# A change to a kernel

A Trainium2 kernel in raw Bass. Each change is traced through the code before it is run; then its result is given, and at the end why.

## The inputs

From the reference program:

~~~python
D_MODEL = 1024
BATCH = 1
SEQ = 1024
DEPTH = 1
POOL_WINDOWS = (2, 4, 8, 16)
N_POOL_GROUPS = len(POOL_WINDOWS)
POOL_WIDTH = D_MODEL
POOL_GROUP = POOL_WIDTH // N_POOL_GROUPS
HEAD_DIM = 64
N_Q_HEADS = D_MODEL // HEAD_DIM
N_KV_HEADS = 2
GQA_GROUP = N_Q_HEADS // N_KV_HEADS
WINDOW = 128
BLOCK = 128
ROPE_DIM = HEAD_DIM // 4
ROPE_THETA = 500000.0
Q_WIDTH = N_Q_HEADS * HEAD_DIM
KV_WIDTH = N_KV_HEADS * HEAD_DIM
D_FF = 2816
CONV_WIDTH = 3
EPS = 1e-6
IN_WIDTH = POOL_WIDTH + Q_WIDTH + 2 * KV_WIDTH + 2 * D_MODEL
DEPTH_2 = 2
CTX_LEN = 256
GRID_W = 64
Q_BLOCK = 128
ROPE_THETA_2 = 10000.0
NORM_EPS = 1e-6
N_MIXERS = 2
GQA_HEADS = 16
GQA_KV_HEADS = 4
GQA_GROUP_2 = GQA_HEADS // GQA_KV_HEADS
GQA_HEAD_DIM = 64
GQA_WIDTH = GQA_HEADS * GQA_HEAD_DIM
GQA_KV_WIDTH = GQA_KV_HEADS * GQA_HEAD_DIM
GQA_IN_COLS = 2 * GQA_KV_WIDTH + 2 * GQA_WIDTH
GQA_CTX_COLS = 2 * GQA_KV_WIDTH
MLA_HEADS = 16
MLA_NOPE = 64
MLA_ROPE = 32
MLA_V = 64
MLA_Q_LORA = 384
def setup_inputs(seed=0):
    out = dict(first_inputs(seed))
    for name, value in second_inputs(seed + 1).items():
        if name != "x":
            out[name + "_2"] = value
    return out
def setup_inputs(seed=0):
    import zlib
    import numpy as np
    out = dict(_drawn_inputs(seed))
    spreads = {}
    factors = {'b_gate': 2.956,
     'q_norm': 8.0,
     'k_norm': 8.0,
     'sinks': 8.0,
     'conv_b': 4.179,
     'ctx_2': 8.0,
     'c_ctx_2': 4.734,
     'l0_b_mod_2': 8.0,
     'l0_norm_2': 8.0,
     'l0_q_norm_2': 8.0,
     'l0_k_norm_2': 8.0,
     'l1_b_mod_2': 8.0,
     'l1_norm_2': 8.0,
     'l1_kv_a_norm_2': 8.0,
     'l1_q_a_norm_2': 8.0,
     'l1_w_q_b_2': 5.495,
     'l1_q_norm_2': 8.0,
     'l1_k_nope_norm_2': 8.0,
     'l1_k_rope_norm_2': 8.0}
    for name, (base, spread) in spreads.items():
        noise = np.random.default_rng([zlib.crc32(name.encode()), seed]).standard_normal(out[name].shape)
        drawn = base * np.exp(spread * noise) if base else spread * noise
        out[name] = __import__('jax').numpy.asarray(drawn.astype(out[name].dtype))
    for name, factor in factors.items():
        out[name] = (out[name] * factor).astype(out[name].dtype)
    return out
~~~

## The kernel

This version passes the check below. Parts that the changes do not touch are left out, as marked.

~~~python
from contextlib import ExitStack
import numpy as np
import concourse.bass as bass
from concourse import mybir
F32 = mybir.dt.float32
R32 = mybir.dt.float32r
I32 = mybir.dt.int32
ALU = mybir.AluOpType
ACT = mybir.ActivationFunctionType
AX = mybir.AxisListType
P = 128
D = 1024
# ... lines 13 to 59 left out
        self.name, self.array, self.first, self.panels, self.cols, upp = spec
        self.units_of = {"kv": [2, 8], "l0_v": [10, 0], "l1_a": [2, 2, 2, 3, 3, 3], "l1_knv": [0] * 4, "l1_qg": [4, 2] * 8}.get(self.name) or [upp] * self.panels
        self.upp = upp
        self.p0, self.u0 = p0, u0
        self.units = sum(self.units_of)
# ... lines 65 to 70 left out
STREAM = {s.name: s for s in STREAMS}
for _i, _s in enumerate(STREAMS):
    _s.next = STREAMS[_i + 1] if _i + 1 < len(STREAMS) else None
    _s.prev = STREAMS[_i - 1] if _i else None
SPLIT_CREDIT = 2
EVAC_CREDIT = 4
def mixed_program(nc, A, out):
    ctx = ExitStack()
    with ctx:
# ... lines 80 to 91 left out
        w_stage = [base.sb(f"w_stage{s}", [P, 1024]) for s in range(2)]
        w_hi = [base.sb(f"w_hi{s}", [P, 1024], R32) for s in range(2)]
        w_lo = [base.sb(f"w_lo{s}", [P, 1024], R32) for s in range(2)]
# ... lines 95 to 116 left out
        w_loaded = [sem(f"w_loaded{s}") for s in range(2)]
        w_hi_done = sem("w_hi_done")
        w_split = sem("w_split")
        units_done = sem("units_done")
# ... lines 121 to 125 left out
        def end_phase(eng, name, wait=True):
            k = ended[name] = ended.get(name, 0) + 1
            eng.drain().then_inc(pe_phase_end if name == "pe" else phase_end, 1)
            if wait:
                wait_phase(eng, k, name != "pe")
        def wait_phase(eng, k, on_pe=True):
            eng.wait_ge(phase_end, 3 * k)
            if on_pe:
                eng.wait_ge(pe_phase_end, k)
        def pairs(eng, count, body, peel=False):
            if peel:
                body(0, False)
            if count > 1 + peel:
                with eng.Fori(int(peel), count - 1) as i:
                    body(i, False)
            body(count - 1, True)
        def panel_src(st, idx):
            return A[st.array][st.first + idx, :, :]
        def load_next(sp, st, i, last):
            for s in range(2):
                nxt, idx = (st.next, s) if last else (st, i * 2 + 2 + s)
                if nxt is None:
                    return
                sp.wait_ge(w_split, idx + (SPLIT_CREDIT + nxt.p0 - 1))
                sp.dma_start(w_stage[s][:, 0:nxt.cols], panel_src(nxt, idx)).then_inc(w_loaded[s], 16)
        def split_panel(pool, st, s, pair, used, idx):
            pool.wait_ge(w_loaded[s], pair * 16 + 16)
            if used is not None:
                pool.wait_ge(units_done, used)
            z = zero[:, 0:1].to_broadcast([P, st.cols])
            pool.tensor_tensor(w_hi[s][:, 0:st.cols], w_stage[s][:, 0:st.cols], z, ALU.add).then_inc(w_hi_done, 1)
# ... lines 157 to 162 stand in the diff
            def body(i, last):
                for s in range(2):
                    if last and s and norm is not None:
                        for x in range(norm.nch - 1):
                            norm.pool_add(pool, i, s, x)
# ... lines 168 to 174 stand in the diff
                        for x in range(norm.nch - 1 if last and s else 0, norm.nch):
                            norm.pool_add(pool, i, s, x)
            pairs(pool, st.panels // 2, body)
        def ring_sp(sp, st, beside=None):
            def body(i, last):
                if beside is not None:
                    beside(i)
                load_next(sp, st, i, last)
            pairs(sp, st.panels // 2, body)
# ... lines 184 to 189 left out
        def project(pe, st, chunks, HH, HL, banks, kt=KT, ready=None, beside=None, first=None, sums=None, tail=None):
            def product(s, c, k, bank):
                o, n = chunks[c]
                w = slice(k * P, (k + 1) * P)
                return split3(pe, BANK[bank][:, 0:n], w_hi[s][:, w], w_lo[s][:, w], HH[:, k, o:o + n], HL[:, k, o:o + n],
                              k == 0, k == kt - 1)
            def together():
                for s in range(2):
                    pe.wait_ge(w_split, SPLIT_CREDIT + st.p0 + s + 1)
# ... lines 199 to 206 left out
                mm.then_inc(units_done, 1)
                for s in range(2):
                    for c in range(1, len(chunks)):
# ... lines 210 to 213 left out
                        mm.then_inc(units_done, 2 if s and c == 1 else 1)
            def last_k_after():
                held = 3 if kt == 6 else 4
                for u in range(4):
                    if u % 2 == 0:
                        pe.wait_ge(w_split, SPLIT_CREDIT + st.p0 + u // 2 + 1)
# ... lines 220 to 225 left out
                    if u == held - 1:
                        ready(0, kt - 1)
                        for v in range(held):
                            product(v // 2, v % 2, kt - 1, v).then_inc(units_done, 1)
                    if u >= held:
                        for k in range(kt):
                            mm = product(u // 2, u % 2, k, u)
                        mm.then_inc(units_done, 1)
            def body(i, last):
# ... lines 235 to 237 left out
                for s in range(2):
                    pe.wait_ge(w_split, i * 2 + (SPLIT_CREDIT + st.p0 + s + 1))
                    for c, (o, n) in enumerate(chunks):
# ... lines 241 to 248 left out
                        mm.then_inc(units_done, 1)
# ... lines 250 to 252 left out
        def add_residual(dve, st, chunks, banks, gate=None, beside=None, to=None):
            U = 2 * len(chunks)
            dve.wait_ge(unit_evac, EVAC_CREDIT + st.u0)
            def body(i, last):
                for u in range(U):
                    s, c = divmod(u, len(chunks))
                    o, n = chunks[c]
                    dve.wait_ge(units_done, i * U + (st.u0 + u + 1))
# ... lines 261 to 274 left out
        def setup_sp(sp):
# ... lines 276 to 280 left out
            for s in range(2):
                sp.dma_start(w_stage[s][:, :], panel_src(STREAMS[0], s)).then_inc(w_loaded[s], 16)
# ... lines 283 to 290 left out
        def setup_pool(pool):
            pool.sem_inc(w_split, SPLIT_CREDIT)
# ... lines 293 to 327 left out
        norm_sems = [sem(f"norm_{x}") for x in ("squares", "sum", "rsqrt", "scaled", "hi", "lo")]
        norms_before = [0, 0]
        class Norm:
# ... lines 331 to 386 left out
            def dve(self, dve):
                for ci, (o, n) in enumerate(self.chunks):
                    dve.wait_ge(self.rs, 2 * (self.c0 + ci) + 2)
                    def low(k):
                        j = ci * self.kt + k
                        dve.wait_ge(self.hi, self.j0 + j + 1)
                        dve.scalar_tensor_tensor(out=self.HL[:, k, o:o + n], in0=self.T[j % 2][:, 0:n],
                                                 scalar=self.shift(k, ci), in1=self.HH[:, k, o:o + n].bitcast(F32),
                                                 op0=ALU.add, op1=ALU.subtract).then_inc(self.lo, 1)
# ... lines 396 to 409 left out
        class NormAhead:
            def __init__(self, st, chunks, gain, shift, T):
                self.st, self.chunks, self.gain, self.shift = st, chunks, gain, shift
                self.order = [2, 0, 1] if len(chunks) > st.upp else list(range(len(chunks)))
                self.nch = len(chunks)
                self.T = T
                self.sq, self.acc, self.sum, self.rs, self.t, self.hi, self.lo = ahead_sems
# ... lines 417 to 422 left out
            def act_squares(self, act):
                U, upp = 2 * self.nch, self.st.upp
                def square(i, u):
                    s, c = u // self.nch, self.order[u % self.nch]
                    o, n = self.chunks[c]
                    if c < upp:
                        act.wait_ge(unit_evac, i * (2 * upp) + (EVAC_CREDIT + self.st.u0 + s * upp + c + 1))
                    act.wait_ge(self.acc, i * U + (self.a0 + u))
                    act.activation(SQ[u % 2][:, 0:n], X[:, bass.ds(i * 2 + s, 1), o:o + n].rearrange("p o n -> p (o n)"),
                                   ACT.Square).then_inc(self.sq, 1)
                def body(i, last):
                    for u in range(U):
# ... lines 435 to 440 stand in the diff
                if self.a0 == 1:
                    pool.sem_inc(self.acc, 1)
                pool.wait_ge(units_done, self.st.u0)
                pool.memset(ACC[:, :], 0.0).then_inc(self.acc, 1)
            def pool_add(self, pool, i, s, x):
                U = 2 * self.nch
                u, c = s * self.nch + x, self.order[x]
                o, n = self.chunks[c]
                pool.wait_ge(self.sq, i * U + (self.j0 + u + 1))
                pool.wait_ge(self.acc, i * U + (self.a0 + u + 1))
                pool.tensor_tensor(ACC[:, o:o + n], ACC[:, o:o + n], SQ[u % 2][:, 0:n], ALU.add).then_inc(self.acc, 1)
            def pe_sum(self, pe, c):
# ... lines 453 to 456 left out
                pe.matmul(SIDE[c % 2][:, 0:n], ones[:, :].bitcast(F32), ACC[:, o:o + n], start=True, stop=True).then_inc(self.sum, 1)
            def act_rsqrt(self, act, c):
                o, n = self.chunks[c]
                r = ACC[:, o:o + n]
                act.wait_ge(self.sum, self.c0 + c + 1)
# ... lines 462 to 476 left out
            def dve(self, dve):
                for c, (o, n) in enumerate(self.chunks):
                    dve.wait_ge(self.rs, 2 * (self.c0 + c) + 2)
                    def low(k):
                        j = self.j0 + c * KT + k
                        dve.wait_ge(self.hi, j + 1)
                        dve.scalar_tensor_tensor(out=self.HL[:, k, o:o + n], in0=self.T[k % 2][:, 0:n],
                                                 scalar=self.shift(k, c), in1=self.HH[:, k, o:o + n].bitcast(F32),
                                                 op0=ALU.add, op1=ALU.subtract).then_inc(self.lo, 1)
# ... lines 486 to 526 left out
        def pool_pe(pe):
            project(pe, STREAM["u"], CHUNKS_X, HH, HL, 4, ready=norm1.ready(pe), first="together")
            st = STREAM["pool"]
            for g in range(4):
                s = g % 2
                pe.wait_ge(w_split, SPLIT_CREDIT + st.p0 + g + 1)
                pe.wait_ge(pool_lo, 2 * g + 2)
                for m in range(2):
                    for c, (o, n) in enumerate(CHUNKS_X):
# ... lines 536 to 541 left out
                        mm.then_inc(units_done, 1)
        def pool_act(act):
            st, sp_ = STREAM["u"], STREAM["pool"]
            def mixed(u):
                act.wait_ge(units_done, sp_.u0 + u + 1)
# ... lines 547 to 549 left out
            for j in range(8):
                if j:
                    act.wait_ge(pool_res, j)
                for c in range(2):
                    u = 2 * j + c
                    act.wait_ge(units_done, st.u0 + u + 1)
                    act.activation(UP[:, PAD + c * C:PAD + c * C + C], BANK[u % 4], ACT.Copy).then_inc(unit_evac, 1)
# ... lines 557 to 566 left out
        def pool_dve(dve):
# ... lines 568 to 572 left out
            for j in range(8):
# ... lines 574 to 589 left out
                dve.scalar_tensor_tensor(out=res[:, PAD:], in0=src[:, PAD:], scalar=1.0 / WINDOWS[g], in1=UP[:, PAD:],
                                         op0=ALU.mult, op1=ALU.subtract).then_inc(pool_res, 1)
# ... lines 592 to 604 left out
        class Heads:
# ... lines 606 to 614 left out
            def act_raw(self, act, j, b, ps, n):
# ... lines 616 to 618 left out
                act.activation(self.b.ZG[b][0:r, 0:n], ps, ACT.Copy, scale=self.gain).then_inc(self.evacuated, 1)
            def act_scale(self, act, j, b, n):
                act.wait_ge(self.mean, j + (self.j0 + 1))
                r = self.b.RS[b][0:self.rows, 0:n]
                act.activation(r, SIDE[b][0:self.rows, 0:n], ACT.Ln, bias=EPS, scale=1.0 / self.dim).then_inc(self.rs, 1)
                act.wait_ge(self.rs, j * 2 + (2 * self.j0 + 1))
                act.activation(r, r, ACT.Exp, scale=-0.5).then_inc(self.rs, 1)
            def dve_finish(self, dve, evac, j, b, o, n, pair):
# ... lines 627 to 644 left out
                dve.wait_ge(self.stored[b], pair * 32 + (16 * self.j0 + 32))
                link(dve.tensor_copy(B.QH[b][0:r, 0:n], t1))
                dve.tensor_tensor(B.QL[b][0:r, 0:n], t1, B.QH[b][0:r, 0:n].bitcast(F32), ALU.subtract)\
# ... lines 648 to 653 left out
            def begin(self, dve):
# ... lines 655 to 658 left out
                    dve.sem_inc(self.stored[b], 32)
            def sp_store(self, sp, j, b, dst_hi, dst_lo, rows, n):
                sp.wait_ge(self.split, j + (self.j0 + 3))
                sp.dma_start(dst_hi, self.b.QH[b][rows, 0:n].bitcast(F32)).then_inc(self.stored[b], 16)
# ... lines 663 to 669 stand in the diff
                    if finish_first:
# ... lines 671 to 676 stand in the diff
        def heads_act(act, hd, st, chunks, banks, per_panel=1):
            act.preload_act_table_set(LN_EXP)
            units = body_units(st, chunks, per_panel)
            U = len(units)
            def begin(i, u):
# ... lines 682 to 688 stand in the diff
            hd.begin(dve)
            def body(i, last):
# ... lines 691 to 696 stand in the diff
            U = len(units)
            def products(i, u):
                s, m, c, o, n = units[u]
                if m == 0 and c == 0:
                    pe.wait_ge(w_split, i * 2 + (SPLIT_CREDIT + st.p0 + s + 1))
                unit_begin(pe, i * U + (st.u0 + u), banks)
                ps = BANK[u % banks][0:width, 0:n]
                for k in range(kt):
                    if ready is not None and s == 0 and m == 0:
                        ready(c, k)
                    at = m * kt * width + k * width
                    mm = split3(pe, ps, w_hi[s][:, at:at + width], w_lo[s][:, at:at + width],
                                HH[:, k, o:o + n], HL[:, k, o:o + n], k == 0, k == kt - 1)
                mm.then_inc(units_done, 1)
            lagged(pe, st, U, products, lambda i, u: hd.pe_mean(pe, i * U + u, u % 2, units[u][4]))
        def heads_sp(sp, hd, st, chunks, stores, per_panel=1):
            units = body_units(st, chunks, per_panel)
            U = len(units)
            def body(i, last):
                load_next(sp, st, i, last)
                for u, (s, m, c, o, n) in enumerate(units):
                    rows, hi, lo = stores(i, s, m, o, n)
                    hd.sp_store(sp, i * U + u, u % 2, hi, lo, rows, n)
            pairs(sp, st.panels // 2, body)
            total = st.panels * len(chunks) * per_panel
            for b in range(2):
                sp.wait_ge(hd.stored[b], 32 + 16 * (hd.j0 + total))
        class Values:
# ... lines 725 to 729 left out
            def units(self, tiles, panels):
                return [(s, t) for s in range(panels) for t in range(tiles)]
            def pe(self, pe, st, first, panels, tiles, u_first, HH, HL, kt, banks):
                for j, (s, t) in enumerate(self.units(tiles, panels)):
                    slot = (first + s) % 2
                    if t == 0:
                        pe.wait_ge(w_split, SPLIT_CREDIT + st.p0 + first + s + 1)
# ... lines 737 to 743 left out
                    mm.then_inc(units_done, 1)
            def act(self, act, st, panels, tiles, u_first, banks):
                for j, _ in enumerate(self.units(tiles, panels)):
                    act.wait_ge(units_done, st.u0 + u_first + j + 1)
                    if j >= 2:
                        act.wait_ge(self.stored[j % 2], 32 * (j // 2))
                    act.activation(self.VH[j % 2][:, :], BANK[(u_first + j) % banks][:, 0:self.width], ACT.Copy).then_inc(self.hi, 1)
            def dve(self, dve, st, panels, tiles, u_first, banks):
                for j, _ in enumerate(self.units(tiles, panels)):
                    dve.wait_ge(self.hi, j + 1)
                    dve.tensor_tensor(self.VL[j % 2][:, :], BANK[(u_first + j) % banks][:, 0:self.width],
                                      self.VH[j % 2][:, :].bitcast(F32), ALU.subtract).then_inc(unit_evac, 1)
# ... lines 756 to 821 left out
        def kv1_pe(pe):
            st = STREAM["kv"]
            pe.wait_ge(w_split, SPLIT_CREDIT + st.p0 + 1)
            for c, (o, n) in enumerate(CHUNKS_X):
# ... lines 826 to 830 left out
                mm.then_inc(units_done, 1)
# ... lines 832 to 834 left out
        def kv1_act(act):
            st = STREAM["kv"]
            for c, (o, n) in enumerate(CHUNKS_X):
                act.wait_ge(units_done, st.u0 + c + 1)
# ... lines 839 to 890 left out
        GATES = STREAM["gates"]
# ... lines 892 to 908 left out
        def swa_sp(sp):
# ... lines 910 to 931 left out
            def load_panel(j):
                nxt, idx = (GATES, j) if j < GATES.panels else (GATES.next, j - GATES.panels)
# ... lines 934 to 961 left out
        def swa_pe(pe):
            def gate(m, k0, k1):
                slot, c = (m // 2) % 2, m % 2
                if k0 == 0:
                    pe.wait_ge(w_split, SPLIT_CREDIT + GATES.p0 + m // 2 + 1)
                    unit_begin(pe, GATES.u0 + m, 2)
                tok = slice(c * C, c * C + C)
                for k in range(k0, k1):
                    w = slice(k * P, (k + 1) * P)
                    mm = split3(pe, gate_ps[m % 2], w_hi[slot][:, w], w_lo[slot][:, w], HH[:, k, tok], HL[:, k, tok],
                                k == 0, k == KT - 1)
                if k1 == KT:
                    mm.then_inc(units_done, 1)
# ... lines 975 to 1056 left out
        def swa_act(act):
            act.preload_act_table_set(LN_EXP)
            sc = 64 ** -0.5
            def gate(m):
                p, attn, c = gate_kind(m)
                z = swa_Z[m % 2][:, :]
                dst = swa_G[p % 2][:, c * C:c * C + C] if attn else z
                act.wait_ge(unit_evac, EVAC_CREDIT + GATES.u0 + m + 1)
                act.activation(z, z, ACT.Exp, scale=-1.0).then_inc(a1["gate_link"], 1)
                act.wait_ge(a1["gate_link"], 2 * m + 1)
                act.activation(z, z, ACT.Ln, bias=1.0).then_inc(a1["gate_link"], 1)
                act.wait_ge(a1["gate_link"], 2 * m + 2)
                if attn and p >= 2:
                    act.wait_ge(a1["fin"], 4 * (p - 1))
                act.activation(dst, z, ACT.Exp, scale=-1.0).then_inc(a1["gate"], 1)
# ... lines 1072 to 1151 left out
        def swa_dve(dve):
# ... lines 1153 to 1161 left out
            def evac(m):
# ... lines 1163 to 1165 left out
                if m >= 2:
                    before, was_attn, _ = gate_kind(m - 2)
                    if was_attn:
                        dve.wait_ge(a1["gate"], m - 1)
# ... lines 1170 to 1173 left out
            def gated(m):
                p, _, c = gate_kind(m)
                dve.wait_ge(a1["gate"], m + 1)
# ... lines 1177 to 1197 left out
            def final(f):
# ... lines 1199 to 1207 left out
                dve.wait_ge(a1["gate"], 4 * p + 3 + t0 // 4)
# ... lines 1209 to 1259 left out
        class MixSplit:
# ... lines 1261 to 1265 left out
            def act(self, act):
                for k in range(KT):
                    act.activation(self.H[:, k, :], self.src[:, k, 0:self.n], ACT.Copy).then_inc(self.hi, 1)
            def dve(self, dve):
                for k in range(KT):
                    dve.wait_ge(self.hi, k + 1)
                    dve.tensor_tensor(self.L[:, k, :], self.src[:, k, 0:self.n], self.H[:, k, :].bitcast(F32),
                                      ALU.subtract).then_inc(self.lo, 1)
# ... lines 1274 to 1315 left out
            conds_act(act, cond_s, 1)
            norm2.act_squares(act)
        def out_dve(dve):
            split1.dve(dve)
# ... lines 1320 to 1325 stand in the diff
                ring_sp(sp, STREAM[f"down{g}"], (lambda i: mods_sp(sp, i + (4 * g + 4), mod_w)) if g < MODS_IN else None)
        def ffn_pe(pe):
            for g, (f0, nf) in enumerate(FFN_GROUPS):
                project(pe, STREAM[f"up{g}"], CHUNKS_X, FH, FL, 4, ready=norm2.ready(pe) if g == 0 else None,
# ... lines 1330 to 1333 left out
        def ffn_act(act):
            act.wait_ge(conv_pad, 2)
            for g, (f0, nf) in enumerate(FFN_GROUPS):
                st = STREAM[f"up{g}"]
                act.wait_ge(unit_evac, EVAC_CREDIT + st.u0)
                with act.Fori(0, nf) as i:
                    for u in range(4):
                        s, c = divmod(u, 2)
                        act.wait_ge(units_done, i * 4 + (st.u0 + u + 1))
                        if c == 0:
                            act.wait_ge(conv_step, i * 6 + (6 * f0 + 3 * s + 3))
                        act.activation(CU[s][:, 2 + c * C:2 + c * C + C], BANK[u], ACT.Copy).then_inc(unit_evac, 1)
# ... lines 1346 to 1349 left out
        def ffn_dve(dve):
# ... lines 1351 to 1354 left out
            for g, (f0, nf) in enumerate(FFN_GROUPS):
                st = STREAM[f"up{g}"]
                with dve.Fori(0, nf) as i:
# ... lines 1358 to 1374 left out
                    dve.wait_ge(hidden, i * 3 + (3 * f0 + CR_HID + 1))
                    dve.tensor_tensor(CY[1][:, :], CY[0][:, :], CY[1][:, :], ALU.mult).then_inc(hidden, 1)
                    dve.wait_ge(hidden, i * 3 + (3 * f0 + CR_HID + 2))
                    dve.tensor_tensor(l, CY[1][:, :], h.bitcast(F32), ALU.subtract).then_inc(hidden, 1)
# ... lines 1379 to 1384 stand in the diff
                self.st, self.chunks, self.banks = st, chunks, banks
                self.U = 2 * len(chunks)
                self.before = st.first // 2 * 16
                self.G = [scope.sb(f"{name}{u}", [P, C]) for u in range(self.U)]
                self.stored = gate_stored
            def pe(self, pe, HH, HL, norm=None):
                pe.wait_ge(unit_evac, EVAC_CREDIT + self.st.u0)
                if norm is None:
                    project(pe, self.st, self.chunks, HH, HL, self.banks)
                else:
                    project(pe, self.st, self.chunks, HH, HL, self.banks, ready=norm.ready(pe), first="together",
                            sums=lambda c: norm.pe_sum(pe, c))
            def act(self, act):
                if not self.before:
                    for u in range(self.U):
                        act.sem_inc(self.stored[u], 16)
                with act.Fori(0, self.st.panels // 2) as i:
                    for u in range(self.U):
                        n = self.chunks[u % len(self.chunks)][1]
                        act.wait_ge(units_done, i * self.U + (self.st.u0 + u + 1))
                        act.wait_ge(self.stored[u], i * 16 + (self.before + 16))
                        act.activation(self.G[u][:, 0:n], BANK[u % self.banks][:, 0:n], ACT.Silu).then_inc(unit_evac, 1)
            def sp(self, sp):
                def body(i, last):
                    load_next(sp, self.st, i, last)
                    for u in range(self.U):
                        s, c = divmod(u, len(self.chunks))
                        o, n = self.chunks[c]
                        sp.wait_ge(unit_evac, i * self.U + (EVAC_CREDIT + self.st.u0 + u + 1))
# ... lines 1414 to 1416 left out
                for u in range(self.U):
                    sp.wait_ge(self.stored[u], self.before + 16 * (self.st.panels // 2 + 1))
# ... lines 1419 to 1424 left out
        class Attention:
            LAG = 3
            def __init__(self, name, scope, chunks, keys, scale, layout, mix, first):
# ... lines 1428 to 1446 left out
                (self.max, self.red, self.diag, self.bcast, self.row_done, self.scores, self.exp, self.hi,
                 self.lo_pool, self.lo_dve, self.pv, self.rden, self.norm, self.fin) = [sem(f"{name}_{x}") for x in (
# ... lines 1449 to 1489 left out
            def wait_lo(self, eng, i, k):
# ... lines 1491 to 1495 left out
                eng.wait_ge(self.lo_dve if mine else self.lo_pool, i * n + (b * n + count))
# ... lines 1497 to 1642 left out
            def low(self, eng, i, k):
                n = self.chunks[self.steps[k][1]][1]
                eng.wait_ge(self.hi, i * self.SB + (k + 1))
                eng.tensor_tensor(self.PL[k % 4][:, 0:n], self.PF[k % 4][:, 0:n], self.PH[k % 4][:, 0:n].bitcast(F32),
                                  ALU.subtract).then_inc(self.lo_dve if self.dve_lo(k) else self.lo_pool, 1)
# ... lines 1648 to 1654 left out
            def dve(self, dve):
# ... lines 1656 to 1658 left out
                dve.sem_inc(self.norm, CR_N)
# ... lines 1660 to 1672 left out
                def final(i, k):
# ... lines 1674 to 1679 left out
                    dve.tensor_tensor(self.T[h, 0:n], self.O[x % 2][0:64, 0:n], self.RD[:, 0:n], ALU.mult)\
                       .then_inc(self.norm, 1)
                    dve.wait_ge(self.norm, i * (2 * NC) + (x + CR_N + 1))
# ... lines 1683 to 1747 left out
        def l0v_pe(pe):
            st = STREAM["l0_v"]
            pe.wait_ge(w_split, SPLIT_CREDIT + st.p0 + 2)
            pe.wait_ge(unit_evac, EVAC_CREDIT + st.u0)
            for t in range(NT):
# ... lines 1753 to 1758 left out
                mm.then_inc(units_done, 1)
# ... lines 1760 to 1775 left out
        def l0out_sp(sp):
            st = STREAM["l0_out"]
# ... lines 1778 to 1782 left out
            pairs(sp, st.panels // 2, body)
# ... lines 1784 to 1787 left out
        def l0out_dve(dve):
            split_l0.dve(dve)
            dve.wait_ge(cond_ready, 4)
            def beside(i, u):
                if u < 4:
                    mods_dve(dve, i * 2 + (16 + u // 2), u % 2, mod_w0, cond_s0)
# ... lines 1794 to 1799 stand in the diff
            gates1.sp(sp)
        def l0_gate(n, c):
            return MOD[:, :, c // 2:c // 2 + 1][:, bass.ds(n + 16, 1), :].rearrange("p o n -> p (o n)")
        lora = Scope()
# ... lines 1804 to 1809 left out
        l1norm = NormAhead(STREAM["l0_out"], CHUNKS_ALL, *modulated(1),
# ... lines 1811 to 1850 left out
        def load_panel(sp, st, idx):
            if idx >= st.panels:
                st, idx = st.next, idx - st.panels
# ... lines 1854 to 1856 left out
            cols = 576 if st.name == "l1_qg" and s == 0 else st.cols
            sp.wait_ge(w_split, SPLIT_CREDIT + st.p0 + idx - 1)
            sp.dma_start(w_stage[s][:, 0:cols], panel_src(st, idx)[:, 0:cols]).then_inc(w_loaded[s], 16)
        def split_free(pool, s, cols, at, free, count):
            pool.wait_ge(w_loaded[s], at)
            pool.wait_ge(free, count)
            z = zero[:, 0:1].to_broadcast([P, cols])
            pool.tensor_tensor(w_hi[s][:, 0:cols], w_stage[s][:, 0:cols], z, ALU.add).then_inc(w_hi_done, 1)
        def split_rest(pool, s, cols, idx):
            pool.wait_ge(w_hi_done, idx)
            pool.tensor_tensor(w_lo[s][:, 0:cols], w_stage[s][:, 0:cols], w_hi[s][:, 0:cols].bitcast(F32), ALU.subtract)\
                .then_inc(w_split, 1)
        def l1_pool(pool):
            a, knv, qg = STREAM["l1_a"], STREAM["l1_knv"], STREAM["l1_qg"]
            def panel(st, idx, cols, free, count):
                s = idx % 2
                split_free(pool, s, cols, idx * 8 + (st.p0 // 2 * 16 + 16 - 8 * s), free, count)
                split_rest(pool, s, cols, idx + (st.p0 + 1))
            for idx, done in ((2, 3), (3, 4), (4, 6), (5, 9)):
                panel(a, idx, 1024, units_done, a.u0 + done)
            panel(knv, 0, 1024, units_done, a.u0 + 12)
            panel(knv, 1, 1024, units_done, a.u0 + 15)
            panel(knv, 2, 1024, v_done, 10)
# ... lines 1880 to 1890 stand in the diff
        def l1a_sp(sp):
            st = STREAM["l1_a"]
            load_panel(sp, st, 2)
            load_panel(sp, st, 3)
# ... lines 1895 to 1898 left out
            for idx in range(4, 8):
                load_panel(sp, st, idx)
        L1A_UNITS = [(s, c) for s in range(6) for c in range(2 if s < 3 else 3)]
        def l1a_pe(pe):
            st = STREAM["l1_a"]
            def product(u, k):
# ... lines 1905 to 1907 left out
                return split3(pe, BANK[u % 6][:, 0:n], w_hi[s % 2][:, w], w_lo[s % 2][:, w], EH[:, k, o:o + n], EL[:, k, o:o + n],
                              k == 0, k == KT - 1)
            pe.wait_ge(w_split, SPLIT_CREDIT + st.p0 + 2)
            pe.wait_ge(unit_evac, EVAC_CREDIT + st.u0)
            ready = l1norm.ready(pe)
            for c in range(2):
# ... lines 1914 to 1918 left out
                for m in mm:
                    m.then_inc(units_done, 1)
            for u in range(4, len(L1A_UNITS)):
                s, c = L1A_UNITS[u]
                if c == 0:
                    pe.wait_ge(w_split, SPLIT_CREDIT + st.p0 + s + 1)
# ... lines 1925 to 1929 left out
                mm.then_inc(units_done, 1)
# ... lines 1931 to 1934 left out
        def l1a_act(act):
            st = STREAM["l1_a"]
            def evac(u):
                s, c = L1A_UNITS[u]
                o, n = CHUNKS_ALL[c]
                act.wait_ge(units_done, st.u0 + ((1, 3, 2, 4)[u] if u < 4 else u + 1))
                to = RAW[:, s, o:o + n] if s < 5 else KRAW[:, o:o + n]
                act.activation(to, BANK[u % 6][:, 0:n], ACT.Copy).then_inc(unit_evac, 1)
# ... lines 1943 to 1961 left out
        def knv_pe(pe):
            st = STREAM["l1_knv"]
            means = heads_kn.pe_mean
            def value(j):
                h, t = divmod(j, NT)
                if t == 0:
                    pe.wait_ge(w_split, SPLIT_CREDIT + st.p0 + 2 * h + 1)
# ... lines 1969 to 1979 left out
            def key(j):
# ... lines 1981 to 1983 left out
                if x == 0:
                    pe.wait_ge(w_split, SPLIT_CREDIT + st.p0 + 2 * h + 2)
# ... lines 1986 to 2012 left out
        def knv_act(act):
            act.preload_act_table_set(LN_EXP)
            def value(j):
# ... lines 2016 to 2018 left out
                act.activation(VH[j % V_RING][:, :], BANK[3 + j % 3], ACT.Copy).then_inc(v_hi, 1)
# ... lines 2020 to 2062 left out
        def rotate_kr(dve, step):
# ... lines 2064 to 2080 left out
            elif step == 6:
                dve.tensor_tensor(KRL[r, :].bitcast(R32), y, h.bitcast(F32), ALU.subtract).then_inc(kr_link, 1)
# ... lines 2083 to 2116 left out
        def qg_sp(sp):
# ... lines 2118 to 2120 left out
            def body(i, last):
# ... lines 2122 to 2125 left out
                for s in range(2):
                    if last:
                        load_panel(sp, st.next, s)
                    else:
                        cols = (576, 1024)[s]
                        sp.wait_ge(w_split, i * 2 + (SPLIT_CREDIT + st.p0 + s + 1))
                        sp.dma_start(w_stage[s][:, 0:cols], A[st.array][i * 2 + (2 + s), :, 0:cols]).then_inc(w_loaded[s], 16)
# ... lines 2133 to 2146 left out
        def qg_pe(pe):
# ... lines 2148 to 2151 left out
            def body(i, last):
                def head(u):
                    m, c = divmod(u, 2)
                    o, n = CHUNKS_X[c]
                    if u == 0:
                        pe.wait_ge(w_split, i * 2 + (SPLIT_CREDIT + st.p0 + 1))
                    unit_begin(pe, i * 6 + (st.u0 + u), 6)
                    for k in range(3):
                        at = m * 288 + k * 96
                        mm = split3(pe, BANK[u][0:96, 0:n], w_hi[0][:, at:at + 96], w_lo[0][:, at:at + 96],
                                    QAH[:, k, o:o + n], QAL[:, k, o:o + n], k == 0, k == 2)
                    mm.then_inc(units_done, 1)
                def gate(first, last_):
                    for x in range(first, last_):
                        c, k = divmod(x, KT)
                        o, n = CHUNKS_X[c]
                        if x == 0:
                            pe.wait_ge(w_split, i * 2 + (SPLIT_CREDIT + st.p0 + 2))
                        if k == 0:
                            unit_begin(pe, i * 6 + (st.u0 + 4 + c), 6)
                        w = slice(k * P, (k + 1) * P)
                        mm = split3(pe, BANK[4 + c], w_hi[1][:, w], w_lo[1][:, w], EH[:, k, o:o + n], EL[:, k, o:o + n],
                                    k == 0, k == KT - 1)
                        if k == KT - 1:
                            mm.then_inc(units_done, 1)
                def mean(u):
                    heads_ql.pe_mean(pe, i * 4 + u, u % 2, C)
                if last:
                    head(0)
                    head(1)
                    mean(0)
                    head(2)
                    gate(0, 2)
                    mean(1)
                    head(3)
                    gate(2, 6)
                    mean(2)
                    gate(6, 10)
                    mean(3)
                    gate(10, 16)
# ... lines 2192 to 2205 stand in the diff
            st = STREAM["l1_qg"]
            for c in range(2):
                act.sem_inc(g1_stored[c], 16)
            def body(i, last):
                act.preload_act_table_set(LN_EXP)
# ... lines 2211 to 2221 stand in the diff
            mla.const_dve(dve, 0)
            def body(i, last):
# ... lines 2224 to 2229 stand in the diff
        MIX1 = mix_last.sb("MIX1", [P, KT, S])
        tmp = Scope()
        mla = Attention("mla", tmp, CHUNKS_X, (range(NT), range(NT)), 96 ** -0.5, "mla", MIX1, mla_first)
        tmp.close()
# ... lines 2234 to 2243 left out
        def store_out(sp):
            st = STREAM["l1_out"]
# ... lines 2246 to 2392 left out
        def _(pe):
# ... lines 2394 to 2420 left out
            split_l0.pe(pe, STREAM["l0_out"], CHUNKS_ALL, 3, lambda c: l1norm.pe_sum(pe, c), (4, 5))
# ... lines 2422 to 2427 left out
            end_phase(pe, "pe")
            mla.pe(pe)
            end_phase(pe, "pe")
            split_l1.pe(pe, STREAM["l1_out"], CHUNKS_X, 4)
# ... lines 2432 to 2438 stand in the diff
            split_stream(pool, STREAM["out"], norm2)
# ... lines 2440 to 2452 stand in the diff
def _panels(w, width, kt=None):
    k, m = w.shape
    return np.ascontiguousarray(w.reshape(k // P, P, m // width, width).transpose(2, 1, 0, 3)).reshape(m // width, P, -1)
def _columns(v):
# ... lines 2457 to 2565 left out
~~~

## The check

Each version is built for the chip and then run in the instruction-level simulator with its race detector on. The run must end, and the outputs must be finite and agree with the reference within bounds. A version can fail by a data race, a semaphore race, a deadlock, NaN or inf, wrong values, a read of memory that it has not written, or a refusal by the build. The simulator fills memory that was never written with NaN and refuses most reads of bytes that still belong to an earlier tile.

## Change 1, to the kernel above

~~~diff
--- before.py
+++ after.py
@@ -157,6 +157,26 @@
             pool.wait_ge(w_hi_done, idx + (st.p0 + 1))
             pool.tensor_tensor(w_lo[s][:, 0:st.cols], w_stage[s][:, 0:st.cols],
                                w_hi[s][:, 0:st.cols].bitcast(F32), ALU.subtract).then_inc(w_split, 1)
+        def split_hi(act, st, s, pair, used, cols=None):
+            cols = st.cols if cols is None else cols
+            act.wait_ge(w_loaded[s], pair * 16 + 16)
+            act.wait_ge(units_done, used)
+            act.activation(w_hi[s][:, 0:cols], w_stage[s][:, 0:cols], ACT.Copy).then_inc(w_hi_done, 1)
+        def split_lo(dve, st, s, idx, cols=None):
+            cols = st.cols if cols is None else cols
+            dve.wait_ge(w_hi_done, idx + (st.p0 + 1))
+            dve.tensor_tensor(w_lo[s][:, 0:cols], w_stage[s][:, 0:cols], w_hi[s][:, 0:cols].bitcast(F32),
+                              ALU.subtract).then_inc(w_split, 1)
+        def next_hi(act, st, i, last, s):
+            if not last:
+                split_hi(act, st, s, i + (st.p0 // 2 + 1), i * (2 * st.upp) + (st.u0 + (s + 1) * st.upp))
+            else:
+                split_hi(act, st.next, s, st.next.p0 // 2, st.u0 + sum(st.units_of[:st.panels - 1 + s]))
+        def next_lo(dve, st, i, last, s):
+            if not last:
+                split_lo(dve, st, s, i * 2 + 2 + s)
+            else:
+                split_lo(dve, st.next, s, s)
         def split_stream(pool, st, norm=None):
             if norm is not None:
                 norm.pool_begin(pool)
@@ -168,7 +188,7 @@
                     if not last:
                         split_panel(pool, st, s, i + (st.p0 // 2 + 1), i * (2 * st.upp) + (st.u0 + (s + 1) * st.upp),
                                     i * 2 + 2 + s)
-                    elif st.next is not None:
+                    elif st.next is not None and not (s and norm is not None):
                         done = st.u0 + sum(st.units_of[:st.panels - 1 + s])
                         split_panel(pool, st.next, s, st.next.p0 // 2, done, s)
                     if norm is not None:
@@ -435,6 +455,8 @@
                         if last and u == U - 1:
                             act.preload_act_table_set(LN_EXP)
                             self.act_rsqrt(act, 0)
+                            act.wait_ge(w_split, SPLIT_CREDIT + self.st.next.p0 + 1)
+                            next_hi(act, self.st, i, True, 1)
                         square(i, u)
                 pairs(act, KT // 2, body)
             def pool_begin(self, pool):
@@ -663,7 +685,7 @@
                 sp.dma_start(dst_lo, self.b.QL[b][rows, 0:n].bitcast(F32)).then_inc(self.stored[b], 16)
         def body_units(st, chunks, per_panel=1):
             return [(s, m, c, o, n) for s in range(2) for m in range(per_panel) for c, (o, n) in enumerate(chunks)]
-        def lagged(eng, st, U, begin, finish, finish_first=False):
+        def lagged(eng, st, U, begin, finish, finish_first=False, after=None):
             begin(0, 0)
             def body(i, last):
                 for u in range(1, U + 1):
@@ -671,6 +693,8 @@
                         finish(i, u - 1)
                     if u < U or not last:
                         begin(i + u // U, u % U)
+                    if after is not None and u < U and (u + 1) % (U // 2) == 0:
+                        after(i, last, 2 * u // U)
                     if not finish_first:
                         finish(i, u - 1)
             pairs(eng, st.panels // 2, body)
@@ -682,7 +706,8 @@
                 n = units[u][4]
                 act.wait_ge(units_done, i * U + (st.u0 + u + 1))
                 hd.act_raw(act, i * U + u, u % 2, BANK[u % banks][0:hd.rows, 0:n], n)
-            lagged(act, st, U, begin, lambda i, u: hd.act_scale(act, i * U + u, u % 2, units[u][4]), finish_first=True)
+            lagged(act, st, U, begin, lambda i, u: hd.act_scale(act, i * U + u, u % 2, units[u][4]), finish_first=True,
+                   after=lambda i, last, s: next_hi(act, st, i, last, s))
         def heads_dve(dve, hd, st, chunks, per_panel=1):
             units = body_units(st, chunks, per_panel)
             U = len(units)
@@ -691,6 +716,8 @@
                 for u in range(U):
                     hd.dve_finish(dve, i * U + (EVAC_CREDIT + st.u0 + u + 1), i * U + u, u % 2, units[u][3], units[u][4],
                                   i * (U // 2) + u // 2)
+                    if (u + 1) % (U // 2) == 0:
+                        next_lo(dve, st, i, last, 2 * u // U)
             pairs(dve, st.panels // 2, body)
         def heads_pe(pe, hd, st, chunks, banks, HH, HL, kt=KT, per_panel=1, width=P, ready=None):
             units = body_units(st, chunks, per_panel)
@@ -1320,6 +1347,7 @@
             dve.wait_ge(cond_ready, 2)
             dve.wait_ge(x_back, 16 * KT)
             add_residual(dve, STREAM["out"], CHUNKS_X, 4, beside=mods_beside(dve, 0))
+            next_lo(dve, STREAM["out"], 0, True, 1)
         def ffn_sp(sp):
             for g in range(len(FFN_GROUPS)):
                 ring_sp(sp, STREAM[f"up{g}"])
@@ -1379,6 +1407,7 @@
                 if g == MODS_IN:
                     mods_finish(dve, 0)
                 add_residual(dve, STREAM[f"down{g}"], CHUNKS_X, 4, beside=mods_beside(dve, 4 * g + 4) if g < MODS_IN else None)
+            next_lo(dve, STREAM["down3"], 0, True, 1)
         gate_stored = [sem(f"gate_stored{u}") for u in range(6)]
         class SiluGates:
             def __init__(self, name, scope, st, chunks, banks):
@@ -1794,6 +1823,7 @@
                 if u == 4 and isinstance(i, int):
                     mods_finish(dve, 1)
             add_residual(dve, STREAM["l0_out"], CHUNKS_ALL, 3, gate=l0_gate, beside=beside)
+            next_lo(dve, STREAM["l0_out"], 0, True, 1)
         def l0g_sp(sp):
             gqa.load_kv(sp, 0, 0)
             gqa.load_q(sp, 0, 0)
@@ -1880,11 +1910,10 @@
             panel(knv, 3, 1024, kn_done, 12)
             panel(qg, 0, 576, v_done, 20)
             panel(qg, 1, 1024, kn_done, 24)
-            for i in range(7):
-                panel(qg, i * 2 + 2, 576, units_done, i * 6 + (qg.u0 + 5))
-                panel(qg, i * 2 + 3, 1024, units_done, i * 6 + (qg.u0 + 6))
-            panel(qg.next, 0, 1024, units_done, qg.u0 + 46)
-            panel(qg.next, 1, 1024, units_done, qg.u0 + 48)
+        def l1_out_pool(pool):
+            st = STREAM["l1_out"]
+            for s in range(2):
+                split_panel(pool, st, s, st.p0 // 2, st.u0, s)
         def park_sp(sp):
             for k in range(KT):
                 sp.dma_start(x_d[k], X[:, k, 0:S]).then_inc(x_parked, 16)
@@ -2192,14 +2221,14 @@
                     return
                 head(0)
                 head(1)
+                head(2)
                 mean(0)
                 gate(0, 5)
                 mean(1)
-                head(2)
-                gate(5, 10)
+                gate(5, 9)
+                head(3)
                 mean(2)
-                head(3)
-                gate(10, 16)
+                gate(9, 16)
                 mean(3)
             pairs(pe, 8, body)
         def qg_act(act):
@@ -2211,11 +2240,15 @@
                 for u in range(4):
                     act.wait_ge(units_done, i * 6 + (st.u0 + ((1, 2, 3, 4) if last else (1, 2, 3, 5))[u]))
                     heads_ql.act_raw(act, i * 4 + u, u % 2, BANK[u][0:96, :], C)
+                    if u == 3 and not last:
+                        split_hi(act, st, 0, i + (st.p0 // 2 + 1), i * 6 + (st.u0 + 5), 576)
                     heads_ql.act_scale(act, i * 4 + u, u % 2, C)
                 for c in range(2):
                     act.wait_ge(units_done, i * 6 + (st.u0 + ((5, 6) if last else (4, 6))[c]))
                     act.wait_ge(g1_stored[c], i * 16 + 16)
                     act.activation(G1[c][:, :], BANK[4 + c], ACT.Silu).then_inc(unit_evac, 1)
+                if not last:
+                    split_hi(act, st, 1, i + (st.p0 // 2 + 1), i * 6 + (st.u0 + 6))
             pairs(act, 8, body)
         def qg_dve(dve):
             st = STREAM["l1_qg"]
@@ -2224,6 +2257,8 @@
                 for u in range(4):
                     o, n = CHUNKS_X[u % 2]
                     heads_ql.dve_finish(dve, i * 6 + (EVAC_CREDIT + st.u0 + u + 1), i * 4 + u, u % 2, o, n, i * 2 + u // 2)
+                    if u >= 2 and not last:
+                        split_lo(dve, st, u - 2, i * 2 + u, (576, 1024)[u - 2])
             pairs(dve, 8, body)
         X2 = lat.sb("X2", [P, KT, S], side="right")
         mix_last = Scope()
@@ -2432,7 +2467,7 @@
         @block.gpsimd
         def _(pool):
             setup_pool(pool)
-            for name in ("u", "pool", "q", "kv"):
+            for name in ("u", "pool", "kv"):
                 split_stream(pool, STREAM[name])
             wait_phase(pool, 5)
             swa_pool(pool)
@@ -2440,13 +2475,14 @@
             for name in ("up0", "down0", "up1", "down1", "up2", "down2", "up3"):
                 split_stream(pool, STREAM[name])
             split_stream(pool, STREAM["down3"], l0norm)
-            for name in ("l0_g1", "l0_q", "l0_k", "l0_v", "l0_g2"):
+            for name in ("l0_g1", "l0_v", "l0_g2"):
                 split_stream(pool, STREAM[name])
             wait_phase(pool, 13)
             gqa.pool(pool)
             split_stream(pool, STREAM["l0_out"], l1norm)
             l1_pool(pool)
             wait_phase(pool, 18)
+            l1_out_pool(pool)
             mla.pool(pool)
             for name in ("l1_out",):
                 split_stream(pool, STREAM[name])
~~~

### Trace

1. Hunks in order.
- @157: new `split_hi` (ACT: `w_stage` to `w_hi`, inc `w_hi_done`), `split_lo` (DVE: `w_lo`, inc `w_split`), `next_hi`, `next_lo`.
- @168: with a norm, Pool no longer splits panel 1 of `st.next`.
- @435: ACT does that panel's high half after a wait on `w_split`.
- @663, @671, @682, @691: `lagged` gains `after`; the head streams split on ACT and DVE.
- @1320, @1379, @1794: DVE adds `next_lo` after three residual loops.
- @1880: Pool drops qg panels 2 to 15; `l1_out_pool` takes l1_out 0 and 1.
- @2192, @2211, @2224: PE order in qg, and the splits on ACT and DVE.
- @2432, @2440: Pool omits q, l0_q and l0_k, and calls `l1_out_pool` after `wait_phase(pool, 18)`.

2. Operands. ACT `Copy` reads fp32 SBUF and writes the R32 tile; DVE subtracts two SBUF tiles of [128, cols]. Both engines reach SBUF, and `ACT.Copy` already writes such high halves in `MixSplit`. Nothing here is illegal, and no new tile is allocated.

3. Norm hook, `out` to `up0`. Could ACT's `w_hi_done` increment overtake Pool's for panel 0? ACT first runs `act.wait_ge(w_split, SPLIT_CREDIT + self.st.next.p0 + 1)`, so Pool's panel 0, high and low, has landed. DVE `next_lo(..., 1)` waits `w_hi_done` >= p0+2, which only ACT's increment can bring. That hand-over is ordered.

4. Can that hook hang? In the last pair Pool splits next panel 0 in s=0, needing only units before the last panel, then adds squares up to nch-1 before ACT's `act_rsqrt(0)`. ACT then waits for all units of the stream; PE and DVE reach them without ACT's last square. The load of panel 1 waits `w_split` at CREDIT+next.p0, already reached. No cycle appears.

5. The hand-back to Pool. Pool's panel 2 of l0_g1 waits `units_done` at u0+upp. `SiluGates.pe` with a norm uses `first="together"`, which waits both panels' `w_split` before any product, so DVE's panel 1 precedes it. For l1_a, PE waits p0+2 first. For up0 the `first=` argument is in lines left out; `together` and `last_k_after` both cover two panels.

6. qg units. For a trip that is not last, PE runs head0 (1), head1 (2), head2 (3), gate0 ending at x=7 inside `gate(5, 9)` (4), head3 (5), gate1 (6). ACT's tuples (1,2,3,5) and (4,6) match. `split_hi(st, 0)` waits u0+5, after all four heads have read slot 0; slot 1 waits u0+6.

7. Is qg panel 1, split by Pool, ordered before ACT's panel 2 at i=0? `gate(0, 5)` opens with a wait for CREDIT+p0+2, and PE performs head3 after it. MATMULs complete in program order, so unit 5 implies Pool's panel 1 is finished. Closed by the x==0 wait. DVE at u=2 waits for ACT's high half, made after `act_raw` of u=3; ACT's `act_scale(3)` comes later and DVE needs it only at u=3. The printed waits make no cycle.

8. l1_out: `split_panel(pool, st, s, st.p0 // 2, st.u0, s)` waits for all qg units and the load, after phase 18. The numbers equal those of the removed pair (qg.u0+48 is st.u0 for panel 1; panel 0 waits longer).

9. Head streams, indices. For two chunks U=4: `after` fires at u=1 (2*1//4=0) and u=3 (6//4=1). For l0_k, U=6: u=2 gives 0, u=5 gives 1. `next_hi` for s=0 waits i*2*upp+u0+upp, the last unit of slot 0. Loads in `heads_sp` come before the stores, so the trips advance.

10. Hand-over from Pool at the head of q. By the original list order, `split_stream(pool, STREAM["pool"])` still splits q0 and q1 on Pool; the new ACT path starts at q2. Write H for `w_hi_done` with base p0. Pool: q0 hi makes H=p0+1, q1 hi makes p0+2, then Pool waits `w_hi_done >= idx + (st.p0 + 1)` = p0+2 before q1's low half. ACT's q2 hi also increments H. What holds it until q1 is done?

11. ACT at i=0, u=1 runs finish(0), begin(1), then `after`: the printed waits on other engines are mean(0), `units_done` >= u0+2, and `w_loaded[0]`. Units 1 and 2 belong to panel 0; PE waits `w_split` at CREDIT+p0+1 for them, which is q0 only. PE issues mean(0) right after unit 2, still before panel 1's wait. The load of q2 waits `idx + (SPLIT_CREDIT + nxt.p0 - 1)` with idx=2, that is CREDIT+p0+1: again q0 only. The load that needs q1 is that of q3.

12. Does a phase end close it? `wait_phase` counts three ends and PE's; Pool's printed block calls `wait_phase` but no `end_phase`, and q1 starts on `units_done` at q.u0 without PE or ACT waiting for its end. No printed line orders Pool's q1 after-split before ACT's q2 increment.

13. So H can reach p0+2 by q0 plus ACT's q2 while Pool's q1 high half is still running: Pool's wait then passes on the wrong increment, and Pool may read `w_hi[1]` early. The Trainium skill's GPSIMD page warns that consecutive Pool instructions are not a barrier between its cores, so that wait is needed. In time, PE's 48 matmuls for q0 probably outlast Pool's two operations, but that is no order.

14. Is DVE also exposed? `next_lo` for q2 follows `dve_finish` of u=1, which needs mean(1); PE issues mean(1) after `products` of u=2, which waits CREDIT+p0+2. DVE's `w_split` increment is therefore ordered after q1. Only ACT's `w_hi_done` increment is loose. l0_q after l0_g1 repeats the pattern.

15. q's last pair splits kv0 and kv1 on ACT and DVE; Pool then waits for kv's first two units, which need kv0 only. The phase calls between q and kv are left out, so nothing is decided there. l0_v is covered by PE's wait for p0+2.

16. Weighing: space, operands, counts and progress hold, and three hand-overs carry a wait. The one at q2, met first, lacks it: Pool's `w_hi_done` wait can be met by either engine's increment. The likely failure is a semaphore race there; a pass remains possible if the detector judges only by the actual timing, since the values would then be right.

Verdict before the run: it fails with a semaphore race (chance of passing: 36 in 100).

### Result

The version failed with a semaphore race.

~~~text
SemaphoreRace: Activation (I-1988) increments semaphore 102:w_hi_done from 14 to 15 and is not ordered after Pool (I-22222)'s wait for it >= 14, which can be met by Pool (I-22220) (incremented it to 14) and also by this update: on hardware the wait may pass after either.
~~~

## Trying a fix

Steps 10 to 13 found it. With q.p0 = 12, Pool's wait for 14 is q1's, I-22220 is q1's high half, and Activation's 14 to 15 is q2's. Each split must wait for the panel before it; `split_panel` needs this too, likely at kv's hand-back.

~~~diff
--- before.py
+++ after.py
@@ -151,4 +151,5 @@
         def split_panel(pool, st, s, pair, used, idx):
             pool.wait_ge(w_loaded[s], pair * 16 + 16)
+            pool.wait_ge(w_split, idx + (SPLIT_CREDIT + st.p0))
             if used is not None:
                 pool.wait_ge(units_done, used)
@@ -161,4 +162,5 @@
             cols = st.cols if cols is None else cols
             act.wait_ge(w_loaded[s], pair * 16 + 16)
+            act.wait_ge(w_split, pair * 2 + (SPLIT_CREDIT + s))
             act.wait_ge(units_done, used)
             act.activation(w_hi[s][:, 0:cols], w_stage[s][:, 0:cols], ACT.Copy).then_inc(w_hi_done, 1)
~~~

For q2 the new wait asks for `w_split` 16, which only q1's low half brings, after Pool's wait for 14. Both waits name the panel before the one split, so no split waits for itself, and DVE's earlier panel needs only heads that ACT has already scaled. The risks are a stream with an odd p0, and an unprinted order in qg or at another buffer that the first race hid. Chance of passing: 72 in 100.

The patched version passed the check.

The pass confirms the wait in `split_hi`, which cures the fault; the patched version was not run on a chip. ACT's high half can no longer overlap the previous panel's split. The `split_panel` wait was not tested alone: "Each split must wait" goes too far where one engine makes both panels' `w_hi_done` increments: from q3 on, ACT's next increment already follows, in its own queue, the one that DVE's wait counted. The patch therefore orders more than the fault needs. Whether kv's hand-back needed a wait rests on left-out lines. DVE's panel does not need "only heads": `dve_finish` also waits for `stored[b]`.

## Why change 1 failed

The message reports an increment that the wait did not count and that is not ordered after the wait. Such an increment is safe when it is ordered after the wait, or after the increments that the wait counted. ACT's q2 increment was ordered after neither Pool's wait for 14 nor q1's high half. Before the change, the printed increments of `w_hi_done` were all Pool's, so its own queue kept them behind its waits.

Chip harm is unclear. An early pass would let the subtract start behind an unfinished add, but both start at partition 0, so each core reads its own partitions.

The trace in hindsight. Steps 10 to 13 decided it.

Step 13's "so that wait is needed" does not follow from the page that it cites: the GPSIMD page warns of partitions that a different core wrote, and both Pool operations start at partition 0, so each core reads its own.

Its "48 matmuls" rests on `split3`, which is left out; step 9's U=6 for l0_k rests on that stream's chunk list, which is left out too. Step 14's claim about mean(1) rests on unprinted waits in `dve_finish`.

The second place, l0_q after l0_g1, gets the same `split_hi` wait in the patched version. At the kv hand-over that step 15 left open, the patched version has a wait in `split_panel`, so its pass does not show whether the left-out lines already ordered it.

To carry over. When some increments of a counting semaphore move to another engine, check at each hand-over that the new engine's first increment is ordered after each earlier wait on the semaphore, whichever engine waits, or after the increments which that wait counts. An order after the data that it needs is not enough by itself.
